# A change to a kernel

A Trainium2 kernel in raw Bass. Each change is traced through the code before it is run; then its result is given, and at the end why.

## The inputs

From the reference program:

~~~python
D_MODEL = 1024
BATCH = 1
SEQ = 1024
DEPTH = 1
DEC_BATCH = 8
DEC_SEQ = 4
PAST_LEN = 8192
PAGE_SIZE = 128
MIX_WIDTH = D_MODEL
POOL_WIDTH = MIX_WIDTH // 2
CONV_WIDTH = MIX_WIDTH - POOL_WIDTH
POOL_WINDOWS = (2, 4, 8, 16)
N_POOL_GROUPS = len(POOL_WINDOWS)
POOL_GROUP = POOL_WIDTH // N_POOL_GROUPS
POOL_STATE = max(POOL_WINDOWS) - 1
CONV_KERNEL = 31
CONV_STATE = CONV_KERNEL - 1
N_IN = POOL_WIDTH + 2 * CONV_WIDTH
PEER_HEADS = 8
PEER_KEY_DIM = 256
PEER_HALF = PEER_KEY_DIM // 2
N_KEYS = 128
N_EXPERTS = N_KEYS * N_KEYS
PEER_TOPK = 16
PEER_BLOCK = 128
N_MOD = 6
EPS = 1e-6
kernel_name = 'hybrid_pool_conformer_peer_adaln_step'
_drawn_inputs = setup_inputs
def setup_inputs(seed: int = 0) -> dict:
    key = jax.random.key(seed)
    ks = jax.random.split(key, 24)
    f32 = jnp.float32
    nrm = lambda k, shp, s: (jax.random.normal(k, shp, f32) * s).astype(f32)
    D = D_MODEL
    return {
        'x_prompt': nrm(ks[0], (BATCH, SEQ, D), 1.0),
        'x_sample': nrm(ks[1], (DEC_BATCH, DEC_SEQ, D), 1.0),
        'state_pool': nrm(ks[2], (DEPTH, DEC_BATCH, POOL_STATE, POOL_WIDTH), 1.0),
        'state_conv': nrm(ks[3], (DEPTH, DEC_BATCH, CONV_STATE, CONV_WIDTH), 0.5),
        'c_prompt': nrm(ks[4], (BATCH, D), 1.0),
        'c_sample': nrm(ks[5], (DEC_BATCH, D), 1.0),
        'w_ada': nrm(ks[6], (DEPTH, D, N_MOD * D), 0.5 * D ** -0.5),
        'b_ada': nrm(ks[7], (DEPTH, N_MOD * D), 0.02),
        'g_norm1': 1.0 + nrm(ks[8], (DEPTH, D), 0.05),
        'g_norm2': 1.0 + nrm(ks[9], (DEPTH, D), 0.05),
        'w_in': nrm(ks[10], (DEPTH, D, N_IN), D ** -0.5),
        'b_in': nrm(ks[11], (DEPTH, N_IN), 0.02),
        'w_pool': nrm(ks[12], (DEPTH, N_POOL_GROUPS, POOL_GROUP, POOL_GROUP), POOL_GROUP ** -0.5),
        'pool_scale': 1.0 + nrm(ks[13], (DEPTH, POOL_WIDTH), 0.1),
        'conv_w': nrm(ks[14], (DEPTH, CONV_KERNEL, 1, CONV_WIDTH), CONV_KERNEL ** -0.5),
        'conv_b': nrm(ks[15], (DEPTH, CONV_WIDTH), 0.02),
        'ln_g': 1.0 + nrm(ks[16], (DEPTH, CONV_WIDTH), 0.05),
        'ln_b': nrm(ks[17], (DEPTH, CONV_WIDTH), 0.02),
        'w_out': nrm(ks[18], (DEPTH, MIX_WIDTH, D), MIX_WIDTH ** -0.5),
        'b_out': nrm(ks[19], (DEPTH, D), 0.02),
        'w_query': nrm(ks[20], (DEPTH, D, PEER_HEADS * PEER_KEY_DIM), D ** -0.5),
        'sub_keys': nrm(ks[21], (DEPTH, PEER_HEADS, 2, N_KEYS, PEER_HALF), PEER_HALF ** -0.5),
        'u_table': nrm(ks[22], (DEPTH, N_EXPERTS, D), D ** -0.5),
        'v_table': nrm(ks[23], (DEPTH, N_EXPERTS, D), PEER_HEADS ** -0.5),
        'g_final': 1.0 + nrm(jax.random.fold_in(key, 99), (D,), 0.05),
    }
def setup_inputs(seed=0):
    import zlib
    import numpy as np
    out = dict(_drawn_inputs(seed))
    spreads = {}
    factors = {'g_norm2': 4.178,
     'b_in': 2.816,
     'pool_scale': 2.735,
     'conv_b': 8.0,
     'ln_g': 6.482,
     'ln_b': 21.447,
     'b_out': 6.887}
    for name, (base, spread) in spreads.items():
        noise = np.random.default_rng([zlib.crc32(name.encode()), seed]).standard_normal(out[name].shape)
        drawn = base * np.exp(spread * noise) if base else spread * noise
        out[name] = __import__('jax').numpy.asarray(drawn.astype(out[name].dtype))
    for name, factor in factors.items():
        out[name] = (out[name] * factor).astype(out[name].dtype)
    return out
~~~

## The kernel

This version passes the check below. Parts that the changes do not touch are left out, as marked.

~~~python
from contextlib import ExitStack
import concourse.bass as bass
from concourse import mybir
F32 = mybir.dt.float32
BF16 = mybir.dt.bfloat16
U32 = mybir.dt.uint32
ALU = mybir.AluOpType
ACT = mybir.ActivationFunctionType
AX = mybir.AxisListType.X
P = 128
D = 1024
KC = D // P
T = 1024
NB = T // P
NS = 8
TS = 4
S = NS * TS
NT = T + S
NR = 1 + NS
# ... lines 20 to 25 left out
GW = G * P
EPS = 1e-6
H = 8
K = 16
NKEY = 128
HALF = 512
CH = 4
RING = 2 * CH
# ... lines 34 to 40 stand in the diff
    x1_dram = nc.dram_tensor("x1_scratch", [NT, D], F32, kind="Internal").ap()
    mod_dram = nc.dram_tensor("mod_scratch", [NR, NMOD * D], F32, kind="Internal").ap()
    with ExitStack() as ctx:
        ps = [ctx.enter_context(nc.psum_tensor(f"bank{i}", [P, HALF], F32)) for i in range(8)]
        ident = ctx.enter_context(nc.sbuf_tensor("ident", [P, P], F32))
        eps_c = ctx.enter_context(nc.sbuf_tensor("eps_c", [P, 1], F32))
        mixer_phase(nc, ps, ident, eps_c, x1_dram, mod_dram, x_prompt, x_sample, state_pool, state_conv, c_prompt,
                    c_sample, w_ada, b_ada, g_norm1, g_norm2, w_in, b_in, w_pool, pool_scale, conv_w, conv_b,
                    ln_g, ln_b, w_out, b_out, pool_prompt, conv_prompt, pool_sample, conv_sample)
        expert_phase(nc, ps, ident, eps_c, x1_dram, mod_dram, w_query, sub_keys, u_table, v_table, g_final,
                     y_prompt, y_sample)
def mixer_phase(nc, ps, ident, eps_c, x1_dram, mod_dram, x_prompt, x_sample, state_pool, state_conv, c_prompt,
                c_sample, w_ada, b_ada, g_norm1, g_norm2, w_in, b_in, w_pool, pool_scale, conv_w, conv_b,
                ln_g, ln_b, w_out, b_out, pool_prompt, conv_prompt, pool_sample, conv_sample):
    with ExitStack() as ctx:
        def sb(name, shape, dt=F32):
            return ctx.enter_context(nc.sbuf_tensor(name, shape, dt))
        def sem(name):
            return ctx.enter_context(nc.semaphore(name))
        wbuf = sb("wbuf", [P, 3 * KC * HALF])
        ada = wbuf[:, :].rearrange("p (r k n) -> p r k n", r=3, k=KC)
        win = wbuf[:, :].rearrange("p (k n) -> p k n", k=KC)
        wout = wbuf[:, 0:KC * D].rearrange("p (k n) -> p k n", k=KC)
        bout = wbuf[0:1, KC * D:KC * D + D]
        rstd_ln = wbuf[:, KC * D + D:KC * D + D + NT]
        ada_b = sb("ada_b", [1, 3, HALF])
        h1t = sb("h1t", [P, KC, NT])
# ... lines 68 to 70 left out
        st_out = flat[0:S, G * NT:G * NT + 4 * GW].rearrange("p (s n) -> p s n", s=4)
# ... lines 72 to 103 left out
        c_in, par_in, g_in, wp_in, bout_in = (sem(n) for n in ("c_in", "par_in", "g_in", "wp_in", "bout_in"))
        ada_in = [sem(f"ada_in{i}") for i in range(3)]
        x_in = [sem(f"x_in{i}") for i in range(3)]
        w_in_in, w_out_in, gt1_in = sem("w_in_in"), sem("w_out_in"), sem("gt1_in")
        const_ready, csil_ready, ct_ps, ct_ready = sem("const_ready"), sem("csil_ready"), sem("ct_ps"), sem("ct_ready")
        par_ps, par_ready = sem("par_ps"), sem("par_ready")
        mod_ps, mod_taken, modrow_ready, modt_ps, modt_ready = (
            sem(n) for n in ("mod_ps", "mod_taken", "modrow_ready", "modt_ps", "modt_ready"))
        mod_stored = sem("mod_stored")
        ss_ready, std_ready, xn_ready, xt_ps, h1_ready = (
            sem(n) for n in ("ss_ready", "std_ready", "xn_ready", "xt_ps", "h1_ready"))
        proj_ps, act_taken, glu_done = sem("proj_ps"), sem("act_taken"), sem("glu_done")
        diff_ready, pool_ps, pool_ready = sem("diff_ready"), sem("pool_ps"), sem("pool_ready")
        new_ready = sem("new_ready")
        conv_done, st_ps, st_ready, st_stored = sem("conv_done"), sem("st_ps"), sem("st_ready"), sem("st_stored")
        mean_ps, xc_ready, sq_ready, var_ps, lnstd_ready, yn_ready, cm_ready = (
            sem(n) for n in ("mean_ps", "xc_ready", "sq_ready", "var_ps", "lnstd_ready", "yn_ready", "cm_ready"))
        mix_ps, x1_ready = sem("mix_ps"), sem("x1_ready")
        x1_stored = [sem(f"x1_stored{i}") for i in range(3)]
        block = ctx.enter_context(nc.Block())
        def rows(i):
# ... lines 125 to 128 left out
        def _(sp):
# ... lines 130 to 132 left out
            for n in range(12):
                if n == 1:
# ... lines 135 to 139 left out
                    sp.dma_start(g1row, g_norm1.broadcast_to([NR, D])).then_inc(g_in, 16)
                    sp.dma_start(g2row, g_norm2.broadcast_to([NR, D])).then_inc(g_in, 16)
# ... lines 142 to 144 left out
                sp.dma_start(ada[:, n % 3], w_ada_v[:, :, n * HALF:(n + 1) * HALF]).then_inc(ada_in[n % 3], 16)
                sp.dma_start(ada_b[:, n % 3], b_ada[:, n * HALF:(n + 1) * HALF]).then_inc(ada_in[n % 3], 16)
            for i in range(3):
                sp.dma_start(xr[0:rows(i), i % 3], x_rows(i)).then_inc(x_in[i % 3], 16)
# ... lines 149 to 152 left out
            for i in range(3, NB + 1):
                sp.wait_ge(xt_ps, i - 2)
                sp.dma_start(xr[0:rows(i), i % 3], x_rows(i)).then_inc(x_in[i % 3], 16)
            sp.wait_ge(mod_stored, 16)
            sp.dma_start(gt1[:, :], mod_dram[0:1, GT1 * D:(GT1 + 1) * D].broadcast_to([P, D])).then_inc(gt1_in, 16)
            for r in range(NS):
                sp.dma_start(gt1s[r * TS:(r + 1) * TS, :], mod_dram[1 + r:2 + r, GT1 * D:(GT1 + 1) * D].broadcast_to([TS, D])).then_inc(gt1_in, 16)
            sp.dma_start(pool_sample[0, :, 0:PS - TS, :], state_pool[0, :, TS:PS, :]).then_inc(st_stored, 16)
            sp.dma_start(conv_sample[0, :, 0:CS - TS, :], state_conv[0, :, TS:CS, :]).then_inc(st_stored, 16)
            for i in range(3):
                sp.wait_ge(xt_ps, NB - 1 + i)
                sp.dma_start(xr[0:rows(i), i % 3], x_rows(i)).then_inc(x_in[i % 3], 16)
# ... lines 165 to 173 left out
            for i in range(NB + 1):
                sp.wait_ge(x1_ready, i + 1)
                sp.dma_start(x1_dram[i * P:i * P + rows(i), :], xr[0:rows(i), i % 3]).then_inc(x1_stored[i % 3], 16)
                if i + 3 <= NB:
                    sp.wait_ge(x1_stored[i % 3], 16 * (i // 3 + 1))
                    sp.dma_start(xr[0:rows(i + 3), i % 3], x_rows(i + 3)).then_inc(x_in[i % 3], 16)
            for i in range(3):
                sp.wait_ge(x1_stored[i], 16 * 3)
            sp.wait_ge(st_stored, 16 * (4 + 2 * NS))
        @block.gpsimd
        def _(pool):
# ... lines 185 to 198 left out
            for g, w in enumerate(WIN):
                pool.wait_ge(act_taken, 2 * g + 2)
                src, srcs, step = zp[:, g], zps[:, g], 1
                for lvl in range(g + 1):
                    dst, dsts, lo = tree[:, lvl % 2], trees[:, lvl % 2], 2 * step - 1
# ... lines 204 to 222 left out
        def _(act):
# ... lines 224 to 259 left out
            for s in range(4):
                act.wait_ge(st_ps, s + 1)
                n = (PS, CS, S, S)[s]
                act.activation(st_out[0:n, s], ps[6 + s % 2][0:n, :], ACT.Copy).then_inc(st_ready, 1)
# ... lines 264 to 275 left out
        def _(dve):
            dve.wait_ge(ct_ps, 1)
            dve.tensor_copy(ct[:, :, :], ps[0][:, 0:KC * NR].rearrange("p (k r) -> p k r", k=KC)).then_inc(ct_ready, 1)
# ... lines 279 to 287 left out
            for n in range(12):
                dve.wait_ge(mod_ps, n + 1)
                dve.tensor_copy(modrow[:, n * HALF:(n + 1) * HALF], ps[5 + n % 3][0:NR, :]).then_inc(mod_taken, 1)
            dve.drain()
            dve.wait_ge(g_in, 32)
            for col, grow in ((SC1, g1row), (SC2, g2row)):
                part = modrow[:, col * D:(col + 1) * D]
# ... lines 295 to 297 left out
            dve.tensor_copy(modt[:, :, :, :], ps[1][:, 0:2 * KC * NR].rearrange("p (a k r) -> p a k r", a=2, k=KC)).then_inc(modt_ready, 1)
# ... lines 299 to 304 left out
            for i in range(NB + 1):
# ... lines 306 to 312 left out
                dve.tensor_scalar(xr[0:n, i % 3], xr[0:n, i % 3], rstd[0:n, i:i + 1], None, ALU.mult).then_inc(xn_ready, 1)
            dve.wait_ge(xt_ps, NB + 1)
            shape = [P, KC, NS, TS]
# ... lines 316 to 319 left out
            dve.tensor_tensor(hs, hs, modt[:, 0, :, 1:NR].unsqueeze(3).broadcast_to(shape), ALU.add).then_inc(h1_ready, 1)
# ... lines 321 to 352 left out
            for c in range(G):
                dve.tensor_tensor(mixt[:, G + c], mixt[:, G + c], rstd_ln, ALU.mult).then_inc(yn_ready, 1)
            dve.wait_ge(gt1_in, 16 * (1 + NS))
            for i in range(NB + 1):
# ... lines 357 to 363 left out
                dve.tensor_tensor(xr[0:n, i % 3], xr[0:n, i % 3], scr[0:n, 0:D], ALU.add).then_inc(x1_ready, 1)
                dve.drain()
        @block.tensor
        def _(pe):
# ... lines 368 to 408 left out
            pe.wait_ge(h1_ready, NB + 1)
# ... lines 410 to 458 left out
            for i in range(NB + 1):
# ... lines 460 to 462 left out
                for h in range(2):
                    bank = ps[2 * (i % 3) + h][0:n, :]
                    pe.matmul(bank, ones1[0:1, 0:n], bout[:, h * HALF:(h + 1) * HALF], start=True, stop=False)
                    for k in range(KC):
                        last = pe.matmul(bank, mixt[:, k, i * P:i * P + n], wout[:, k, h * HALF:(h + 1) * HALF],
                                         start=False, stop=(k == KC - 1))
                last.then_inc(mix_ps, 1)
def expert_phase(nc, ps, ident, eps_c, x1_dram, mod_dram, w_query, sub_keys, u_table, v_table, g_final,
                 y_prompt, y_sample):
    with ExitStack() as ctx:
        def sb(name, shape, dt=F32):
            return ctx.enter_context(nc.sbuf_tensor(name, shape, dt))
        def sem(name):
            return ctx.enter_context(nc.semaphore(name))
        wq = sb("wq", [P, KC, 2 * H * P])
        keyt = sb("keyt", [P, 2 * H, NKEY])
        u_ring = sb("u_ring", [P, RING, D])
        v_ring = sb("v_ring", [P, RING, D])
        krow = v_ring[:, 0:2, :].rearrange("p a (b k) -> p (a b) k", k=P)
        mod2 = sb("mod2", [P, 3, D])
        gfin = sb("gfin", [P, D])
        x1 = sb("x1", [P, D])
        h2n = sb("h2n", [P, D])
        h2c = sb("h2c", [P, D])
        y = sb("y", [P, D])
        scratch = sb("scratch", [P, D])
        h2t = sb("h2t", [P, KC, P])
        qt = sb("qt", [P, 4, P])
        s_sb = sb("s_sb", [P, 4, NKEY])
        s_rep = sb("s_rep", [P, NKEY])
        sv = sb("sv", [P, 4, K])
        si = sb("si", [P, 4, K], U32)
        sif = sb("sif", [P, 4, K])
        comb = sb("comb", [P, K * K])
        comb_rep = sb("comb_rep", [P, K * K])
        fpos = sb("fpos", [P, 2, K], U32)
        fhalf = sb("fhalf", [P, 2, 2 * K], U32)
        fhalff = sb("fhalff", [P, 2, 2 * K])
        hot = sb("hot", [P, 2, K, K])
        keyno = sb("keyno", [P, 2, 2, K])
        iota = sb("iota", [P, K])
        fv = sb("fv", [P, H, K])
# ... lines 505 to 511 stand in the diff
        mark = sb("mark", [1, 1])
        sel = sb("sel", [P, P])
        dot = sb("dot", [P, K])
        gel = sb("gel", [P, K])
        act_w = sb("act_w", [P, K])
# ... lines 517 to 523 stand in the diff
            sem(n) for n in ("u_free", "v_free", "dot_free", "dot_ready", "gel_done", "diag_ready"))
# ... lines 525 to 533 stand in the diff
        acc = ps[0:2]
# ... lines 535 to 561 stand in the diff
                for r in range(NS):
# ... lines 563 to 571 stand in the diff
                    p0 = q * S + r * TS
                    sp.dma_start(mod2[p0:p0 + TS, GT], mod_dram[1 + r:2 + r, GT2 * D:(GT2 + 1) * D].broadcast_to([TS, D])).then_inc(mod2_in, 16)
            sp.wait_ge(y_ready, NB + 1)
            sp.dma_start(y_sample.rearrange("b t d -> (b t) d"), y[0:S, :]).then_inc(y_stored, 16)
            sp.wait_ge(y_stored, (NB + 1) * 16)
        @block.gpsimd
        def _(pool):
            pool.memset(sel[:, :], 0.0)
            pool.memset(zeros[:, :], 0.0)
            pool.memset(none[:, :], 0)
            for k in range(K):
                pool.memset(iota[:, k:k + 1], float(k))
            for q in range(-3, 4):
                pool.drain()
                pool.affine_select(out=sel[:, :], in_=sel[:, :], compare_op=ALU.not_equal, fill=1.0, base=q * S,
                                   pattern=[[-1, P]], channel_multiplier=1)
            pool.drain().then_inc(const2, 1)
            pool.drain().then_inc(turns, 1)
            def turn(n, ready, count):
                pool.wait_ge(turns, n + 1)
                pool.wait_ge(ready, count)
                pool.tensor_tensor(mark[:, :], iota[0:1, 0:1], iota[0:1, 1:2], ALU.add).then_inc(turns, 1)
            def chunk(n, c):
                for a, (ring, landed, free, table) in enumerate(((u_ring, u_in, u_free, u_rows), (v_ring, v_in, v_free, v_rows))):
                    turn(2 * n + a, free, n + 1)
                    for j in range(CH):
                        slot = c % 2 * CH + j
                        pool.indirect_dma_start(ring[:, slot], None, table,
# ... lines 600 to 628 stand in the diff
            last.then_inc(key_ready, 1)
# ... lines 630 to 653 stand in the diff
                act.drain()
                act.wait_ge(v_free, n + 1)
# ... lines 656 to 697 stand in the diff
                dve.drain()
                dve.scalar_tensor_tensor(out=h2n[:, :], in0=x1[:, :], scalar=st[:, 2:3], in1=mod2[:, A2], op0=ALU.mult, op1=ALU.mult)
                dve.drain()
                dve.tensor_tensor(h2n[:, :], h2n[:, :], mod2[:, S2], ALU.add).then_inc(h2_ready, 1)
            def top16(vals, idx, src, rep):
                dve.max(vals[:, 0:8], src)
                dve.drain()
                dve.match_replace(rep, vals[:, 0:8], src, -3.0e38)
                dve.max_index(idx[:, 0:8], vals[:, 0:8], src)
                dve.drain()
# ... lines 708 to 758 stand in the diff
                for j in range(CH):
                    slot = c % 2 * CH + j
                    dve.wait_ge(u_in[slot], 16 * (r + 1))
                    last = dve.tensor_tensor_reduce(u_ring[:, slot], u_ring[:, slot], h2c[:, :], 1.0, 0.0, ALU.mult, ALU.add,
# ... lines 763 to 797 stand in the diff
                dve.wait_ge(fin_std, b + 1)
                dve.reciprocal(st[:, 5:6], st[:, 4:5])
# ... lines 800 to 815 stand in the diff
            for i in range(2 * H):
# ... lines 817 to 836 stand in the diff
            def zero(start):
                for i in range(2):
                    last = pe.matmul(acc[i][:, :], zeros[0:1, 0:P], zeros[0:1, :], start=start, stop=not start, skip_group_check=True)
                return last
            def chunk(n, c, r):
                pe.wait_ge(diag_ready, n + 1)
                for j in range(CH):
                    slot = c % 2 * CH + j
                    pe.wait_ge(v_in[slot], 16 * (r + 1))
                    for i in range(2):
# ... lines 847 to 876 stand in the diff
_OUTS = [(1, T, D), (NS, TS, D), (1, 1, PS, GW), (1, 1, CS, GW), (1, NS, PS, GW), (1, NS, CS, GW)]
def kernel(**inputs):
    import numpy as _np
    import concourse.bacc as _bacc
    from concourse import mybir as _mybir
    from concourse.bass_utils import run_bass_kernel_spmd as _run
    nc = _bacc.Bacc("TRN2", target_bir_lowering=False, num_devices=1)
    arrays, args = {}, []
    for name in _INS:
        a = _np.ascontiguousarray(inputs[name])
        arrays[f"in_{name}_dram"] = a
        args.append(nc.dram_tensor(f"in_{name}_dram", a.shape, _mybir.dt.from_np(a.dtype), kind="ExternalInput").ap())
    for i, shape in enumerate(_OUTS):
        args.append(nc.dram_tensor(f"out_{i}_dram", shape, _mybir.dt.float32, kind="ExternalOutput").ap())
# ... lines 891 to 893 left out
~~~

## The check

Each version is built for the chip and then run in the instruction-level simulator with its race detector on. The run must end, and the outputs must be finite and agree with the reference within bounds. A version can fail by a data race, a semaphore race, a deadlock, NaN or inf, wrong values, a read of memory that it has not written, or a refusal by the build. The simulator fills memory that was never written with NaN and refuses most reads of bytes that still belong to an earlier tile.

## Change 1, to the kernel above

~~~diff
--- before.py
+++ after.py
@@ -34,7 +34,9 @@
 CPH = K // CH
 SH1, SC1, GT1, SH2, SC2, GT2 = range(NMOD)
 REG = [(0, HALF), (HALF, HALF), (T, S)]
-FE_PARTS = 4
+PARTS = 4
+PK = H * K // PARTS
+PIECES = 6
 def build(nc, x_prompt, x_sample, state_pool, state_conv, c_prompt, c_sample, w_ada, b_ada, g_norm1, g_norm2,
           w_in, b_in, w_pool, pool_scale, conv_w, conv_b, ln_g, ln_b, w_out, b_out, w_query, sub_keys,
           u_table, v_table, g_final, y_prompt, y_sample, pool_prompt, conv_prompt, pool_sample, conv_sample):
@@ -505,7 +507,6 @@
         fsum = sb("fsum", [P, H])
         gaten = sb("gaten", [P, H, K])
         gatec = sb("gatec", [P, H, K])
-        eidf = sb("eidf", [P, H * K])
         eidn = sb("eidn", [P, H * K], U32)
         eidc = sb("eidc", [P, H * K], U32)
         none = sb("none", [P, H * K], U32)
@@ -517,7 +518,8 @@
         diag = sb("diag", [P, RING, P])
         zeros = sb("zeros", [1, HALF], BF16)
         st = sb("st", [P, 6])
-        wq_in, key_in, mod2_in, gfin_in, x1_in, y_in = (sem(n) for n in ("wq_in", "key_in", "mod2_in", "gfin_in", "x1_in", "y_in"))
+        wq_in = [sem(f"wq_in{i}") for i in range(PARTS)]
+        key_in, mod2_in, gfin_in, x1_in, y_in = (sem(n) for n in ("key_in", "mod2_in", "gfin_in", "x1_in", "y_in"))
         u_in = [sem(f"u_in{i}") for i in range(RING)]
         v_in = [sem(f"v_in{i}") for i in range(RING)]
         u_free, v_free, dot_free, dot_ready, gel_done, diag_ready = (
@@ -525,9 +527,9 @@
         const2, key_ps, key_ready = sem("const2"), sem("key_ps"), sem("key_ready")
         ss_done, std_done, h2_ready, h2_ps, h2t_ready = (sem(n) for n in ("ss_done", "std_done", "h2_ready", "h2_ps", "h2t_ready"))
         q_ps, qt_ready, s_ps, s_taken = sem("q_ps"), sem("qt_ready"), sem("s_ps"), sem("s_taken")
-        turns, eid_low = sem("turns"), sem("eid_low")
-        top_ready, exp_ready, found, eid_taken, cur_ready, gate_used = (
-            sem(n) for n in ("top_ready", "exp_ready", "found", "eid_taken", "cur_ready", "gate_used"))
+        turns = sem("turns")
+        top_ready, exp_ready, found, eid_taken, gate_taken = (
+            sem(n) for n in ("top_ready", "exp_ready", "found", "eid_taken", "gate_taken"))
         acc_ready, acc_free, fin_ss, fin_std, y_ready, y_stored = (
             sem(n) for n in ("acc_ready", "acc_free", "fin_ss", "fin_std", "y_ready", "y_stored"))
         u_rows, v_rows = u_table[0], v_table[0]
@@ -535,27 +537,53 @@
         S2, A2, GT = range(3)
         LAST = NB - 1
         NCH = H * CPH
+        NCP = NCH // PARTS
+        steady = {"norm": {0: 1}, "query": {}, "piece": {}, "soft": {}}
+        first = {"norm": {9: 1}, "query": {}, "piece": {}, "soft": {}}
+        for part in range(PARTS):
+            steady["query"][1 + 6 * part] = [(1, part)]
+            for i in range(PIECES):
+                steady["piece"][3 + 6 * part + i] = [(1, part, i)]
+            steady["soft"][3 + 6 * part + PIECES - 2] = [(1, part)]
+            if part:
+                first["query"][3 * part - 3] = [(0, part)]
+                for i in range(PIECES):
+                    first["piece"].setdefault(3 * part - 3 + i // 2, []).append((0, part, i))
+                first["soft"][3 * part - 3 + (PIECES - 2) // 2] = [(0, part)]
+            first["query"][10 + 4 * part] = [(1, part)]
+            for i, late in enumerate((0, 0, 1, 2, 2, 3)):
+                first["piece"].setdefault(11 + 4 * part + late, []).append((1, part, i))
+            first["soft"][11 + 4 * part + 2] = [(1, part)]
+        none_beside = {"norm": {}, "query": {}, "piece": {}, "soft": {}}
         block = ctx.enter_context(nc.Block())
         @block.sync
         def _(sp):
-            sp.dma_start(krow, sub_keys[0].rearrange("h p m k -> m (h p) k")).then_inc(key_in, 16)
             sp.dma_start(x1[:, :], x1_dram[0:P, :]).then_inc(x1_in, 16)
             for a, col in enumerate((SH2, SC2, GT2)):
                 sp.dma_start(mod2[:, a], mod_dram[0:1, col * D:(col + 1) * D].broadcast_to([P, D])).then_inc(mod2_in, 16)
-            for q in range(4):
+            sp.dma_start(krow, sub_keys[0].rearrange("h p m k -> m (h p) k")).then_inc(key_in, 16)
+            for q in range(PARTS):
                 sp.dma_start(wq[:, :, q * HALF:(q + 1) * HALF],
-                             w_query[0, :, q * HALF:(q + 1) * HALF].rearrange("(k p) n -> p k n", p=P)).then_inc(wq_in, 16)
+                             w_query[0, :, q * HALF:(q + 1) * HALF].rearrange("(k p) n -> p k n", p=P)).then_inc(wq_in[q], 16)
             sp.dma_start(gfin[:, :], g_final.rearrange("(a d) -> a d", a=1).broadcast_to([P, D])).then_inc(gfin_in, 16)
             sp.dma_start(y[:, :], x1_dram[0:P, :]).then_inc(y_in, 16)
-            def rest(b, src_next, dst):
+            def x1_load(f):
+                sp.wait_ge(h2_ready, f)
+                sp.dma_start(x1[:, :], x1_dram[bass.ds(f * P, P), :]).then_inc(x1_in, 16)
+            def store(b):
                 sp.wait_ge(y_ready, b + 1)
-                sp.dma_start(dst, y[:, :]).then_inc(y_stored, 16)
+                sp.dma_start(y_prompt[0, bass.ds(b * P, P), :], y[:, :]).then_inc(y_stored, 16)
                 sp.wait_ge(y_stored, (b + 1) * 16)
-                sp.dma_start(y[:, :], src_next).then_inc(y_in, 16)
-            with sp.Fori(0, LAST) as b:
-                sp.wait_ge(h2_ready, b + 1)
-                sp.dma_start(x1[:, :], x1_dram[bass.ds((b + 1) * P, P), :]).then_inc(x1_in, 16)
-                rest(b, x1_dram[bass.ds((b + 1) * P, P), :], y_prompt[0, bass.ds(b * P, P), :])
+            def y_load(b):
+                sp.dma_start(y[:, :], x1_dram[bass.ds(b * P, P), :]).then_inc(y_in, 16)
+            x1_load(1)
+            x1_load(2)
+            with sp.Fori(1, LAST - 1) as b:
+                store(b - 1)
+                y_load(b)
+                x1_load(b + 2)
+            store(LAST - 2)
+            y_load(LAST - 1)
             sp.wait_ge(h2_ready, LAST + 1)
             for q in range(4):
                 sp.dma_start(x1[q * S:(q + 1) * S, :], x1_dram[T:NT, :]).then_inc(x1_in, 16)
@@ -563,9 +591,9 @@
                     p0 = q * S + r * TS
                     for a, col in enumerate((SH2, SC2)):
                         sp.dma_start(mod2[p0:p0 + TS, a], mod_dram[1 + r:2 + r, col * D:(col + 1) * D].broadcast_to([TS, D])).then_inc(mod2_in, 16)
-            sp.wait_ge(y_ready, LAST + 1)
-            sp.dma_start(y_prompt[0, LAST * P:T, :], y[:, :]).then_inc(y_stored, 16)
-            sp.wait_ge(y_stored, (LAST + 1) * 16)
+            store(LAST - 1)
+            y_load(LAST)
+            store(LAST)
             for q in range(4):
                 sp.dma_start(y[q * S:(q + 1) * S, :], x1_dram[T:NT, :]).then_inc(y_in, 16)
                 for r in range(NS):
@@ -600,29 +628,29 @@
                                                 bass.IndirectOffsetOnAxis(ap=eidc[:, c * CH + j:c * CH + j + 1], axis=0)
                                                 ).then_inc(landed[slot], 16)
             def gathers(b):
-                half = H * K // 2
-                pool.wait_ge(found, b + 1)
-                pool.tensor_tensor(eidc[:, 0:half], eidn[:, 0:half], none[:, 0:half], ALU.add).then_inc(eid_low, 1)
-                pool.wait_ge(eid_low, b + 1)
                 for c in range(NCH):
-                    if c == CPH:
+                    if c % NCP == 0:
+                        part = c // NCP
+                        cols = slice(part * PK, (part + 1) * PK)
                         pool.wait_ge(turns, 2 * (b * NCH + c) + 1)
-                        pool.tensor_tensor(eidc[:, half:], eidn[:, half:], none[:, half:], ALU.add).then_inc(eid_taken, 1)
-                        pool.wait_ge(eid_taken, b + 1)
+                        pool.wait_ge(found, b * PARTS + part + 1)
+                        pool.tensor_tensor(eidc[:, cols], eidn[:, cols], none[:, cols], ALU.add).then_inc(eid_taken, 1)
+                        pool.wait_ge(eid_taken, b * PARTS + part + 1)
                     chunk(b * NCH + c, c)
-            with pool.Fori(0, LAST) as b:
+            gathers(0)
+            with pool.Fori(1, LAST) as b:
                 gathers(b)
             gathers(LAST)
-            pool.wait_ge(found, NB + 1)
-            for slot in range(CH, RING):
-                pool.wait_ge(v_in[slot], 16 * (NB * NCH // 2))
+            pool.wait_ge(found, (NB + 1) * PARTS)
             for q in range(4):
-                last = pool.tensor_copy(eidc[q * S:(q + 1) * S, 0:2 * K], eidn[q * S:(q + 1) * S, q * 2 * K:(q + 1) * 2 * K])
-            pool.drain()
-            for c in range(2 * CPH):
+                rows = slice(q * S, (q + 1) * S)
+                pool.tensor_tensor(eidc[rows, 0:PK], eidn[rows, q * PK:(q + 1) * PK], none[rows, 0:PK], ALU.add).then_inc(eid_taken, 1)
+            pool.wait_ge(eid_taken, NB * PARTS + 4)
+            for c in range(NCP):
                 chunk(NB * NCH + c, c)
         @block.scalar
         def _(act):
+            gate = gatec[:, :, :].rearrange("p h k -> p (h k)")
             act.wait_ge(key_ps, 1)
             for i in range(4):
                 last = act.activation(keyt[:, 4 * i:4 * i + 4, :], ps[2 + i][:, :].rearrange("p (a m) -> p a m", a=4), ACT.Copy)
@@ -630,24 +658,23 @@
             def root(f, col, ready, done):
                 act.wait_ge(ready, f + 1)
                 act.activation(st[:, col + 1:col + 2], st[:, col:col + 1], ACT.Sqrt, bias=eps_c[:, :], scale=1.0 / D).then_inc(done, 1)
-            def norm(f):
-                root(f, 0, ss_done, std_done)
-                act.wait_ge(h2_ps, f + 1)
-                for i in range(2):
-                    last = act.activation(h2t[:, 4 * i:4 * i + 4, :], ps[2 + i][:, :].rearrange("p (a t) -> p a t", a=4), ACT.Copy)
-                last.then_inc(h2t_ready, 1)
             def query(f, part):
-                act.wait_ge(q_ps, f * FE_PARTS + part + 1)
+                if part == 0:
+                    act.wait_ge(h2_ps, f + 1)
+                    for i in range(2):
+                        last = act.activation(h2t[:, 4 * i:4 * i + 4, :], ps[2 + i][:, :].rearrange("p (a t) -> p a t", a=4), ACT.Copy)
+                    last.then_inc(h2t_ready, 1)
+                act.wait_ge(q_ps, f * PARTS + part + 1)
                 act.activation(qt[:, :, :], ps[4][:, :].rearrange("p (a t) -> p a t", a=4), ACT.Copy).then_inc(qt_ready, 1)
-            def softmax(f):
-                act.wait_ge(top_ready, f + 1)
-                act.activation(gaten[:, :, :], gaten[:, :, :], ACT.Exp).then_inc(exp_ready, 1)
+            def softmax(f, part):
+                act.wait_ge(top_ready, f * PARTS + part + 1)
+                g = gaten[:, 2 * part:2 * part + 2, :]
+                act.activation(g, g, ACT.Exp).then_inc(exp_ready, 1)
             def chunk(n, c, fold):
                 c0 = c % CPH * CH
                 act.wait_ge(dot_ready, n + 1)
                 act.activation(gel[:, c0:c0 + CH], dot[:, c0:c0 + CH], ACT.Gelu).then_inc(dot_free, 1)
                 act.drain()
-                gate = gatec[:, :, :].rearrange("p h k -> p (h k)")
                 for j in range(CH):
                     act.activation(act_w[:, c0 + j:c0 + j + 1], gel[:, c0 + j:c0 + j + 1], ACT.Copy,
                                    scale=gate[:, c * CH + j:c * CH + j + 1])
@@ -656,42 +683,46 @@
                 for j in range(CH):
                     last = act.activation(diag[:, c % 2 * CH + j, :], fold[:, :], ACT.Copy, scale=act_w[:, c0 + j:c0 + j + 1])
                 last.then_inc(diag_ready, 1)
-            def block_steps(b, retrieve):
-                f = b + 1
-                for h in range(H if retrieve else 2):
-                    if retrieve:
-                        if h == 0:
-                            norm(f)
-                            query(f, 0)
-                        if h in (2, 4, 5):
-                            query(f, {2: 1, 4: 2, 5: 3}[h])
-                        if h == H - 1:
-                            softmax(f)
-                    if h == 0:
-                        act.wait_ge(cur_ready, b + 1)
-                    for c in range(h * CPH, (h + 1) * CPH):
-                        chunk(b * NCH + c, c, ident if retrieve else sel)
-                act.drain().then_inc(gate_used, 1)
-                root(b, 3, fin_ss, fin_std)
-            norm(0)
-            for part in range(FE_PARTS):
-                query(0, part)
-            softmax(0)
-            with act.Fori(0, LAST) as b:
-                block_steps(b, True)
-            block_steps(LAST, True)
+            def block_steps(b, beside, chunks, is_first=False):
+                for c in range(chunks):
+                    if c % NCP == 0:
+                        part = c // NCP
+                        if chunks == NCH:
+                            act.wait_ge(found, b * PARTS + part + 1)
+                            act.activation(gatec[:, 2 * part:2 * part + 2, :], gaten[:, 2 * part:2 * part + 2, :], ACT.Copy)
+                        else:
+                            act.wait_ge(found, (b + 1) * PARTS)
+                            for q in range(4):
+                                act.activation(gatec[q * S:(q + 1) * S, 0:2, :], gaten[q * S:(q + 1) * S, 2 * q:2 * q + 2, :], ACT.Copy)
+                        act.drain().then_inc(gate_taken, 1)
+                    chunk(b * NCH + c, c, ident if chunks == NCH else sel)
+                    if c == 0 and not is_first:
+                        root(b - 1, 3, fin_ss, fin_std)
+                    if c in beside["norm"]:
+                        root(b + 1, 0, ss_done, std_done)
+                    for df, part in beside["query"].get(c, []):
+                        query(b + df, part)
+                    for df, part in beside["soft"].get(c, []):
+                        softmax(b + df, part)
+            root(0, 0, ss_done, std_done)
+            query(0, 0)
+            softmax(0, 0)
+            block_steps(0, first, NCH, True)
+            with act.Fori(1, LAST) as b:
+                block_steps(b, steady, NCH)
+            block_steps(LAST, steady, NCH)
             act.wait_ge(const2, 1)
-            block_steps(NB, False)
+            block_steps(NB, none_beside, NCP)
+            root(NB, 3, fin_ss, fin_std)
         @block.vector
         def _(dve):
             dve.drain().then_inc(u_free, 2)
             dve.drain().then_inc(v_free, 2)
             dve.drain().then_inc(dot_free, CPH)
             dve.drain().then_inc(acc_free, 1)
-            dve.drain().then_inc(gate_used, 1)
             dve.wait_ge(const2, 1)
-            def norm(f):
-                dve.wait_ge(x1_in, 16 * (f + 1) if not (isinstance(f, int) and f == NB) else 16 * (NB + 4))
+            def norm(f, loads):
+                dve.wait_ge(x1_in, 16 * loads)
                 dve.tensor_tensor_reduce(scratch[:, :], x1[:, :], x1[:, :], 1.0, 0.0, ALU.mult, ALU.add, st[:, 0:1]).then_inc(ss_done, 1)
                 dve.wait_ge(std_done, f + 1)
                 dve.reciprocal(st[:, 2:3], st[:, 1:2])
@@ -708,51 +739,63 @@
                 dve.max(vals[:, 8:16], rep)
                 dve.drain()
                 dve.max_index(idx[:, 8:16], vals[:, 8:16], rep)
-            def retrieve(f, part):
-                dve.wait_ge(s_ps, f * FE_PARTS + part + 1)
-                dve.tensor_copy(s_sb[:, :, :], ps[5][:, :].rearrange("p (a m) -> p a m", a=4)).then_inc(s_taken, 1)
-                dve.drain()
-                for i in range(4):
-                    top16(sv[:, i], si[:, i], s_sb[:, i], s_rep[:, :])
+                dve.drain()
+            def key_top(i):
+                top16(sv[:, i], si[:, i], s_sb[:, i], s_rep[:, :])
+            def pair_top(part, j):
+                dve.tensor_tensor(comb[:, :].rearrange("p (a b) -> p a b", a=K), sv[:, 2 * j].unsqueeze(2).broadcast_to([P, K, K]),
+                                  sv[:, 2 * j + 1].unsqueeze(1).broadcast_to([P, K, K]), ALU.add)
+                dve.drain()
+                top16(fv[:, 2 * part + j], fpos[:, j], comb[:, :], comb_rep[:, :])
+            def key_numbers(a):
+                shape = [P, 2, K, K]
+                dve.tensor_tensor(hot[:, :, :, :], fhalff[:, :, a * K:(a + 1) * K].unsqueeze(3).broadcast_to(shape),
+                                  iota[:, :].unsqueeze(1).unsqueeze(1).broadcast_to(shape), ALU.is_equal)
+                dve.drain()
+                dve.tensor_tensor(hot[:, :, :, :], hot[:, :, :, :], sif[:, a:4:2, :].unsqueeze(2).broadcast_to(shape), ALU.mult)
+                dve.drain()
+                dve.tensor_reduce(keyno[:, a], hot[:, :, :, :], AX, ALU.add)
+                dve.drain()
+            def piece(f, part, i, own=False):
+                g = gaten[:, 2 * part:2 * part + 2, :]
+                if i == 0:
+                    dve.wait_ge(s_ps, f * PARTS + part + 1)
+                    dve.tensor_copy(s_sb[:, :, :], ps[5][:, :].rearrange("p (a m) -> p a m", a=4)).then_inc(s_taken, 1)
                     dve.drain()
-                dve.tensor_copy(sif[:, :, :], si[:, :, :])
-                for j in range(2):
-                    c3 = comb[:, :].rearrange("p (a b) -> p a b", a=K)
-                    dve.tensor_tensor(c3, sv[:, 2 * j].unsqueeze(2).broadcast_to([P, K, K]),
-                                      sv[:, 2 * j + 1].unsqueeze(1).broadcast_to([P, K, K]), ALU.add)
+                    key_top(0)
+                elif i == 1:
+                    key_top(1)
+                    key_top(2)
+                elif i == 2:
+                    key_top(3)
+                    dve.tensor_copy(sif[:, :, :], si[:, :, :])
+                    pair_top(part, 0)
+                elif i == 3:
+                    pair_top(part, 1)
+                    dve.tensor_scalar(fhalf[:, :, 0:K], fpos[:, :, :], 4, None, ALU.logical_shift_right)
+                    dve.tensor_scalar(fhalf[:, :, K:2 * K], fpos[:, :, :], K - 1, None, ALU.bitwise_and)
                     dve.drain()
-                    top16(fv[:, 2 * part + j], fpos[:, j], comb[:, :], comb_rep[:, :])
+                    dve.tensor_copy(fhalff[:, :, :], fhalf[:, :, :])
+                elif i == 4:
+                    if not own:
+                        dve.wait_ge(gate_taken, (f - 1) * PARTS + part + 1)
+                    fvp = fv[:, 2 * part:2 * part + 2, :]
+                    dve.tensor_tensor(g, fvp, fvp[:, :, 0:1].broadcast_to([P, 2, K]), ALU.subtract)
+                    dve.drain().then_inc(top_ready, 1)
+                    key_numbers(0)
+                else:
+                    key_numbers(1)
+                    if not own:
+                        dve.wait_ge(eid_taken, (f - 1) * PARTS + part + 1)
+                    dve.scalar_tensor_tensor(out=eidn[:, part * PK:(part + 1) * PK].rearrange("p (a k) -> p a k", a=2),
+                                             in0=keyno[:, 0], scalar=float(NKEY), in1=keyno[:, 1], op0=ALU.mult, op1=ALU.add)
+                    dve.wait_ge(exp_ready, f * PARTS + part + 1)
+                    dve.tensor_reduce(fsum[:, 0:2], g, AX, ALU.add)
                     dve.drain()
-                dve.tensor_scalar(fhalf[:, :, 0:K], fpos[:, :, :], 4, None, ALU.logical_shift_right)
-                dve.tensor_scalar(fhalf[:, :, K:2 * K], fpos[:, :, :], K - 1, None, ALU.bitwise_and)
-                dve.drain()
-                dve.tensor_copy(fhalff[:, :, :], fhalf[:, :, :])
-                for a in range(2):
-                    shape = [P, 2, K, K]
+                    dve.reciprocal(fsum[:, 0:2], fsum[:, 0:2])
                     dve.drain()
-                    dve.tensor_tensor(hot[:, :, :, :], fhalff[:, :, a * K:(a + 1) * K].unsqueeze(3).broadcast_to(shape),
-                                      iota[:, :].unsqueeze(1).unsqueeze(1).broadcast_to(shape), ALU.is_equal)
-                    dve.drain()
-                    dve.tensor_tensor(hot[:, :, :, :], hot[:, :, :, :],
-                                      sif[:, a:4:2, :].unsqueeze(2).broadcast_to(shape), ALU.mult)
-                    dve.drain()
-                    dve.tensor_reduce(keyno[:, a], hot[:, :, :, :], AX, ALU.add)
-                dve.drain()
-                dve.scalar_tensor_tensor(out=eidf[:, part * 2 * K:(part + 1) * 2 * K].rearrange("p (a k) -> p a k", a=2),
-                                         in0=keyno[:, 0], scalar=float(NKEY), in1=keyno[:, 1], op0=ALU.mult, op1=ALU.add)
-            def finish_retrieval(f, first):
-                dve.drain()
-                dve.tensor_tensor(gaten[:, :, :], fv[:, :, :], fv[:, :, 0:1].broadcast_to([P, H, K]), ALU.subtract).then_inc(top_ready, 1)
-                dve.wait_ge(exp_ready, f + 1)
-                dve.tensor_reduce(fsum[:, :], gaten[:, :, :], AX, ALU.add)
-                dve.drain()
-                dve.reciprocal(fsum[:, :], fsum[:, :])
-                dve.drain()
-                dve.tensor_tensor(gaten[:, :, :], gaten[:, :, :], fsum[:, :].unsqueeze(2).broadcast_to([P, H, K]), ALU.mult)
-                if not first:
-                    dve.wait_ge(eid_taken, f)
-                dve.tensor_copy(eidn[:, :], eidf[:, :])
-                dve.drain().then_inc(found, 1)
+                    dve.tensor_tensor(g, g, fsum[:, 0:2].unsqueeze(2).broadcast_to([P, 2, K]), ALU.mult)
+                    dve.drain().then_inc(found, 1)
             def chunk(n, c, r):
                 c0 = c % CPH * CH
                 dve.wait_ge(dot_free, n + 1)
@@ -763,35 +806,13 @@
                                                     dot[:, c0 + j:c0 + j + 1])
                 dve.drain().then_inc(dot_ready, 1)
                 dve.drain().then_inc(u_free, 1)
-            def block_steps(b, prompt):
-                f = b + 1
-                dve.wait_ge(gate_used, b + 1)
-                dve.tensor_copy(h2c[:, :], h2n[:, :])
-                if prompt:
-                    dve.tensor_copy(gatec[:, :, :], gaten[:, :, :])
-                else:
-                    for q in range(4):
-                        dve.tensor_copy(gatec[q * S:(q + 1) * S, 0:2, :], gaten[q * S:(q + 1) * S, 2 * q:2 * q + 2, :])
-                dve.drain().then_inc(cur_ready, 1)
-                for h in range(H if prompt else 2):
-                    if prompt:
-                        if h == 0:
-                            if isinstance(b, int):
-                                dve.wait_ge(mod2_in, 16 * (3 + 4 * NS * 2))
-                            norm(f)
-                        if h in (1, 3, 5, 6):
-                            retrieve(f, {1: 0, 3: 1, 5: 2, 6: 3}[h])
-                        if h == H - 1:
-                            finish_retrieval(f, False)
-                    for c in range(h * CPH, (h + 1) * CPH):
-                        chunk(b * NCH + c, c, b * (NCH // 2) + c // 2)
+            def finish(b, loads, mods):
                 dve.wait_ge(acc_ready, b + 1)
-                if not prompt:
-                    dve.wait_ge(mod2_in, 16 * (3 + 4 * NS * 3))
+                dve.wait_ge(mod2_in, 16 * mods)
                 for i in range(2):
                     dve.tensor_tensor(scratch[:, i * HALF:(i + 1) * HALF], acc[i][:, :], mod2[:, GT, i * HALF:(i + 1) * HALF], ALU.mult)
                 dve.drain().then_inc(acc_free, 1)
-                dve.wait_ge(y_in, 16 * (b + 1) if prompt else 16 * (NB + 4))
+                dve.wait_ge(y_in, 16 * loads)
                 dve.tensor_tensor(y[:, :], y[:, :], scratch[:, :], ALU.add)
                 dve.drain()
                 dve.tensor_tensor_reduce(scratch[:, :], y[:, :], y[:, :], 1.0, 0.0, ALU.mult, ALU.add, st[:, 3:4]).then_inc(fin_ss, 1)
@@ -800,16 +821,31 @@
                 dve.drain()
                 dve.scalar_tensor_tensor(out=y[:, :], in0=y[:, :], scalar=st[:, 5:6], in1=gfin[:, :], op0=ALU.mult, op1=ALU.mult).then_inc(y_ready, 1)
                 dve.drain()
+            def block_steps(b, beside, chunks, is_first=False, loads=None):
+                dve.drain()
+                dve.tensor_copy(h2c[:, :], h2n[:, :])
+                dve.drain()
+                for c in range(chunks):
+                    chunk(b * NCH + c, c, b * (NCH // 2) + c // 2)
+                    if c == 0 and not is_first:
+                        finish(b - 1, b, 3)
+                    if c in beside["norm"]:
+                        norm(b + 1, loads or b + 2)
+                        dve.drain()
+                    for df, part, i in beside["piece"].get(c, []):
+                        piece(b + df, part, i, own=is_first and df == 0)
             dve.wait_ge(mod2_in, 16 * 3)
-            norm(0)
-            for part in range(FE_PARTS):
-                retrieve(0, part)
-            finish_retrieval(0, True)
+            norm(0, 1)
+            for i in range(PIECES):
+                piece(0, 0, i, own=True)
             dve.wait_ge(gfin_in, 16)
-            with dve.Fori(0, LAST) as b:
-                block_steps(b, True)
-            block_steps(LAST, True)
-            block_steps(NB, False)
+            block_steps(0, first, NCH, True)
+            with dve.Fori(1, LAST) as b:
+                block_steps(b, steady, NCH)
+            dve.wait_ge(mod2_in, 16 * (3 + 4 * NS * 2))
+            block_steps(LAST, steady, NCH, loads=NB + 4)
+            block_steps(NB, none_beside, NCP)
+            finish(NB, NB + 4, 3 + 4 * NS * 3)
         @block.tensor
         def _(pe):
             pe.wait_ge(key_in, 16)
@@ -817,20 +853,22 @@
                 last = pe.transpose(ps[2 + i // 4][:, i % 4 * P:(i % 4 + 1) * P], krow[:, i, :], ident[:, :])
             last.then_inc(key_ps, 1)
             pe.wait_ge(key_ready, 1)
-            def norm(f):
-                pe.wait_ge(h2_ready, f + 1)
-                for k in range(KC):
-                    last = pe.transpose(ps[2 + k // 4][:, k % 4 * P:(k % 4 + 1) * P], h2n[:, k * P:(k + 1) * P], ident[:, :])
-                last.then_inc(h2_ps, 1)
-                pe.wait_ge(h2t_ready, f + 1)
-            def query(f, part):
+            def query(f, part, own=False):
+                if part == 0:
+                    pe.wait_ge(h2_ready, f + 1)
+                    for k in range(KC):
+                        last = pe.transpose(ps[2 + k // 4][:, k % 4 * P:(k % 4 + 1) * P], h2n[:, k * P:(k + 1) * P], ident[:, :])
+                    last.then_inc(h2_ps, 1)
+                    pe.wait_ge(h2t_ready, f + 1)
+                if own:
+                    pe.wait_ge(wq_in[part], 16)
                 for i in range(4):
                     for k in range(KC):
                         last = pe.matmul(ps[4][:, i * P:(i + 1) * P], wq[:, k, (part * 4 + i) * P:(part * 4 + i + 1) * P], h2t[:, k, :],
                                          start=(k == 0), stop=(k == KC - 1))
                 last.then_inc(q_ps, 1)
-                pe.wait_ge(qt_ready, f * FE_PARTS + part + 1)
-                pe.wait_ge(s_taken, f * FE_PARTS + part)
+                pe.wait_ge(qt_ready, f * PARTS + part + 1)
+                pe.wait_ge(s_taken, f * PARTS + part)
                 for i in range(4):
                     last = pe.matmul(ps[5][:, i * P:(i + 1) * P], qt[:, i, :], keyt[:, part * 4 + i, :], start=True, stop=True)
                 last.then_inc(s_ps, 1)
@@ -847,30 +885,21 @@
                         last = pe.matmul(acc[i][:, :], diag[:, slot, :], v_ring[:, slot, i * HALF:(i + 1) * HALF],
                                          start=False, stop=False, skip_group_check=True)
                 last.then_inc(v_free, 1)
-            def block_steps(b, prompt):
-                f = b + 1
-                for h in range(H if prompt else 2):
-                    if prompt:
-                        if h == 0:
-                            norm(f)
-                            query(f, 0)
-                        if h in (2, 4, 5):
-                            query(f, {2: 1, 4: 2, 5: 3}[h])
-                    if h == 0:
-                        pe.wait_ge(acc_free, b + 1)
-                        zero(True)
-                    for c in range(h * CPH, (h + 1) * CPH):
-                        chunk(b * NCH + c, c, b * (NCH // 2) + c // 2)
+            def block_steps(b, beside, chunks, is_first=False):
+                pe.wait_ge(acc_free, b + 1)
+                zero(True)
+                for c in range(chunks):
+                    chunk(b * NCH + c, c, b * (NCH // 2) + c // 2)
+                    for df, part in beside["query"].get(c, []):
+                        query(b + df, part, own=is_first and df == 0)
                 zero(False).then_inc(acc_ready, 1)
-            pe.wait_ge(wq_in, 16 * 4)
             pe.wait_ge(const2, 1)
-            norm(0)
-            for part in range(FE_PARTS):
-                query(0, part)
-            with pe.Fori(0, LAST) as b:
-                block_steps(b, True)
-            block_steps(LAST, True)
-            block_steps(NB, False)
+            query(0, 0, own=True)
+            block_steps(0, first, NCH, True)
+            with pe.Fori(1, LAST) as b:
+                block_steps(b, steady, NCH)
+            block_steps(LAST, steady, NCH)
+            block_steps(NB, none_beside, NCP)
 _INS = ['x_prompt', 'x_sample', 'state_pool', 'state_conv', 'c_prompt', 'c_sample', 'w_ada', 'b_ada', 'g_norm1', 'g_norm2',
         'w_in', 'b_in', 'w_pool', 'pool_scale', 'conv_w', 'conv_b', 'ln_g', 'ln_b', 'w_out', 'b_out', 'w_query', 'sub_keys',
         'u_table', 'v_table', 'g_final']
~~~

### Trace

1. The hunks, in order.
- Constants: `PARTS = 4`, `PK = 32`, `PIECES = 6`; NB = 8, LAST = 7, NCH = 32, NCP = 8.
- `eidf` goes; `wq_in` becomes four semaphores; `eid_low`, `cur_ready` and `gate_used` go; `gate_taken` arrives.
- Tables `steady` and `first` place norm, query, piece and softmax after chunk c.
- SP: `krow` is loaded later; `x1_load`, `store`, `y_load` are reordered.
- Pool: `eidc` is copied per part; the `v_in` waits before the sample copy go.
- ACT: copies `gaten` to `gatec` per part; `root(b - 1, 3, ...)` moves to chunk 0.
- DVE: retrieval is cut into six pieces, `eidn` is written directly, `finish(b - 1)` moves to chunk 0.
- PE: the transposes into banks 2 and 3 move into `query`; `wq_in[part]` is waited per part.

2. The tables. Steady: norm at 0; queries at 1, 7, 13, 19; part p pieces at 3+6p to 8+6p; softmax at 7, 13, 19, 25. First, f = 0: queries at 0, 3, 6; pieces two per chunk over 0 to 8; softmax at 2, 5, 8. First, f = 1: norm at 9; queries at 10, 14, 18, 22; pieces at 11+4p to 14+4p; softmax at 13, 17, 21, 25. No key is overwritten. Each of `q_ps`, `s_ps`, `s_taken`, `top_ready`, `exp_ready` and `found` is posted by one engine, part after part, so they count f*4+part+1 in order.

3. Do the "taken" waits form a cycle? Piece 4 of (f, p) waits `gate_taken` ≥ (f-1)*4+p+1, posted by ACT before chunk 8p of block f-1. Steady piece 4 follows chunks 7, 13, 19, 25, against 0, 8, 16, 24. First: 13, 17, 21, 25. Piece 5 waits the same count of `eid_taken`, posted by Pool before gathering chunk 8p, which DVE has consumed by then. In block 0, chunk 8 needs `found` ≥ 2 (after chunk 2), chunk 16 needs 3 (chunk 5), chunk 24 needs 4 (chunk 8). Every producer stands earlier.

4. The block boundary, b = 1, n = 32. PE waits `acc_free` ≥ 2, posted in `finish(0)` after DVE chunk 32. That chunk needs its u gather; Pool's preceding turn waits `v_free` ≥ 32, which is 2 plus PE chunks up to 29. `finish(0)` waits `acc_ready` ≥ 1, from `zero(False)` after PE chunk 31. It waits `fin_std` ≥ 1, from ACT after chunk 32, which needs `v_free` ≥ 33, PE chunk 30. DVE runs finish then norm, and ACT runs the two roots in that order. PE work of block 1 is needed nowhere in this chain.

5. Query and softmax on one chunk, steady c = 7. ACT waits `q_ps` from PE after PE chunk 7, whose `diag_ready` ACT has already posted. PE's `s_taken` wait was met at c = 3. ACT then waits `top_ready`, posted after DVE chunk 7; DVE waits `exp_ready` only after chunk 8. In block 0 at c = 2, pieces 4 and 5 are adjacent; ACT chunk 2 needs `dot_ready` ≥ 3 and PE chunk 0, both earlier. No cycle.

6. SP counts. `x1`: load 0, `x1_load(1)`, `x1_load(2)`, then b = 1 to 5 loads 3 to 7; eight loads, plus four for the sample. `norm(b + 1, b + 2)` waits 32 at b = 0 and 128 at b = 6; block 7 waits 192. `y`: load 0, loop 1 to 5, `y_load(6)`, `y_load(7)`; `finish(b - 1, b, 3)` waits 16·b, 128 at b = 8; the last waits 192. Each `y_load` follows `y_stored`. The Trainium skill, "DMA: Bandwidth & Descriptors", warns that shared semaphores are safe only at the full count of what is in flight; these waits are full counts.

7. `mod2`. The 64 sample loads of S2 and A2 follow `h2_ready` ≥ 8, from `norm(7)` in block 6. The DVE wait for 16·67 before block 7 needs only SP's `store(5)`, met by `finish(5)` in block 6. The GT loads follow `store(LAST)`, which waits `y_ready` ≥ 8, after `finish(7)` has read GT. The final wait, 16·99, is the total.

8. Can `eidc` be overwritten under a gather? Columns 32p to 32p+31 were last read by chunks 8p to 8p+7 of the previous block. At b = 1, c = 0, Pool has passed `u_free` ≥ 32 and `v_free` ≥ 32, so DVE and PE have finished chunk 29, having waited `u_in` and `v_in`. The readers were chunks 0 to 7. The sample copy writes columns 0 to 31, last read by chunks 224 to 231; Pool has passed both waits at 256, covering chunk 253. The removed `v_in` waits are therefore redundant. `eid_taken` ≥ 36 is 32 plus all four copies and replaces the drain; DVE waits at most 32.

9. `gaten` and `gatec`. DVE writes `g`, drains, posts `top_ready`; ACT's Exp posts `exp_ready`; DVE scales, drains, posts `found`; ACT copies, drains, posts `gate_taken`. Earlier reads of `gatec` as `scale` are followed by the printed `act.drain()`. The sample copy waits `found` ≥ 36 and fills columns 0 to 31, exactly what chunks 0 to 7 read.

10. DVE neighbours. The Trainium skill, "VectorE: DVE Perf Modes", says consecutive ops are not safe for read-after-write. `top16` now ends in a drain. The `sif` copy is covered by the drain in `pair_top`. The `fhalff` copy is undrained, but `dve.drain().then_inc(top_ready, 1)` precedes `key_numbers(0)`. `keyno` is drained before the `eidn` write, and that write before `found`. The `h2c` copy has a drain on each side, ahead of norm's write to `h2n`. `finish` ends in a drain before norm reuses `scratch`.

11. PE side. `h2n` is rewritten at c = 9 of block 0, after DVE waited `s_ps` ≥ 4, which follows the transposes. ACT rewrites `h2t` after `h2_ps`; the Trainium skill, "PSUM — Partial Sum Buffer", states matmuls complete in program order, so earlier queries have read it. Banks 2 to 5 stay guarded by `h2t_ready`, `qt_ready` and `s_taken`. All four `wq_in` are waited through `own`. `krow` aliases `v_ring`; the first gather follows `found` ≥ 1, hence `key_ready`.

12. Operands. `eidn` is a U32 output in SBUF from fp32 inputs; 128·a+b ≤ 16383 is an exact integer. All 128 columns are written for f = 0 before Pool reads them. Whether the builder restricts that output dtype for `scalar_tensor_tensor`, the Trainium skill does not say. Pool's sample operands share start partitions 0, 32, 64, 96. SBUF use shrinks.

13. Weighing. No cycle, miscount or unordered access turned up. The riskiest new access is the sample write to `eidc` without the `v_in` waits, closed by `pool.wait_ge(ready, count)` in `turn`. The remaining exposure is a builder refusal of the U32 output or of the longer loop bodies. The version is expected to pass.

Verdict before the run: it passes the check (chance of passing: 82 in 100).

### Result

The version failed with a data race.

~~~text
RaceCondition: Serialization hazard (Pool instruction with Q7 core 2 reading SBUF partitions 32-47 then Pool instruction with Q7 core 0 reading SBUF partitions 32-47): the earlier instruction completes at semaphore $163 >= 2048 and engine Pool has only waited for $163 >= 2032 when the current instruction issues; two Q7 cores both reading, or both writing, the same 16 SBUF partitions at the same time can corrupt data and hang the Pool engine (seen on trn2 hardware). Make the Pool engine wait for the earlier instruction's completion before it issues the current one.
Earlier instruction:
I-5315 :  PL DMACopy out=[dt.float32@u_ring_set:[[8192, 128], [1, 1024]]] in=[dt.float32@in_u_table_dram_set:[[1024, 16384], [1, 1024]], dt.uint32@eidc_set+120:[[128, 128], [1, 1]], R[Pool_last_index_5313]] queue=qPoolDynamic mode=Copy oob_is_err=True cce_op=AluOpType.bypass single_packet=False ant_dge_precooked=False  update:S[u_in0]+=16
Current instruction:
I-5372 :  PL TensorTensor out=[dt.uint32@eidc_set+4096:[[128, 32], [1, 32]]] in=[dt.uint32@eidn_set+4128:[[128, 32], [1, 32]], dt.uint32@none_set+4096:[[128, 32], [1, 32]]] op=AluOpType.add  update:S[eid_taken]++1
~~~

## Trying a fix

The current instruction is the sample copy for q = 1: out `eidc` +4096 is row 32, column 0. Here the Pool compute instruction counts its Q7 cores from partition 32, where its operands start, so core 0 reads partitions 32-47. The earlier gather reads `eidc` column 120, chunk 30 of block 7 (n = 254), slot 0, with core 2 on those partitions. Slot 0 reaches 16*128 = 2048 there; the last turns need only 2 + 254 = 256 in `u_free` and `v_free`, hence chunk 253, so 2032 is proven. Removing the `v_in` waits exposed this; disjoint columns do not help. Pool must have the outstanding gathers complete before the copies. Waiting on all slots of both rings covers chunks 30 and 31. Per-part copies and `mark` start at partition 0, so keep the native cores.

~~~diff
--- before.py
+++ after.py
@@ -643,4 +643,7 @@
             gathers(LAST)
             pool.wait_ge(found, (NB + 1) * PARTS)
+            for slot in range(RING):
+                pool.wait_ge(u_in[slot], 16 * (NB * NCH // 2))
+                pool.wait_ge(v_in[slot], 16 * (NB * NCH // 2))
             for q in range(4):
                 rows = slice(q * S, (q + 1) * S)
~~~

Each slot takes 16 gathers in each of 8 blocks, so 16*128 = 2048 completes every prompt gather before any offset copy. All were issued already, so these waits cannot deadlock, and the sample increments come after them. The four copies touch disjoint partitions, and `eid_taken` at 36 separates them from the sample gathers. The remaining risk is a fault in the reordered tail that this message hid, which weighs little. Chance of passing: 88 in 100.

The patched version passed the check.

The run confirms that completing the gathers before the offset copies removes the reported race, and no further fault showed; the patched version was not run on a chip. The patch cures the fault and keeps the four sample copies on Pool. The 16 waits match the 16 gathers of chunks 254 and 255, one per slot of each ring. Whether fewer waits would do was not tested.

## Why change 1 failed

The rule comes from the message: two Q7 cores must not both read, or both write, the same 16 SBUF partitions at once, whatever the tensor. `found` ≥ 36 follows chunk 26 of block 7 and adds nothing about the later gathers.

The passing kernel waited for the last gathers issued, through `v_in` of slots 4 to 7, before its `tensor_copy`. That likely protected it; those waits alone were not run in the changed version.

On trn2 such a meeting has been seen to corrupt data and hang the engine, as the message says; whether the cores meet depends on timing.

The trace in hindsight. Step 8 went wrong: "Pool has passed both waits at 256, covering chunk 253. The removed `v_in` waits are therefore redundant." The count is right, the conclusion false. The step took the waits to guard only columns 0 to 31 of `eidc` against overwrite. Its own number leaves the gathers of chunks 254 and 255 possibly in flight, reading `eidc` on all 128 partitions when the copies issue.

The removed waits pointed to another purpose. They covered slots 4 to 7 at 16·128, chunk 255's v gathers, far later than the overwrite needs, and they stood before Pool copies that start at partitions 32, 64 and 96.

Step 12 noted "start partitions 0, 32, 64, 96" only for legality and did not look at the Pool neighbours. Step 13 named the right instruction but closed it with `pool.wait_ge(ready, count)`, which does not reach chunk 254. The patched version waits for that chunk and the next on every slot.

To carry over. When a change adds or moves a GpSimd compute instruction that starts at a non-zero partition, or removes a completion wait between it and other GpSimd work, list the GpSimd instructions that may still be in flight. Include the index reads of indirect DMAs. Check which core reads or writes which 16 partitions in each, not only the columns being overwritten: two different cores must not both read, or both write, the same 16 at once. A removed wait that is later than the presumed hazard needs likely guards something else.
